# A change to a kernel

A Trainium2 kernel in raw Bass. Each change is traced through the code before it is run; then its result is given, and at the end why.

## The inputs

From the reference program:

~~~python
D_MODEL = 1024
BATCH = 1
SEQ = 256
DEPTH = 2
N_BRANCH = 4
A_HEADS = 4
A_HEAD_DIM = 128
A_WIDTH = A_HEADS * A_HEAD_DIM
IDX_HEADS = 4
IDX_DIM = 64
TOPK_MAX = 256
CB_WIDTH = 512
CB_CONV = 31
CC_WIDTH = 512
CC_CONV = 3
SB_HEADS = 4
SB_HEAD_DIM = 128
SB_WIDTH = SB_HEADS * SB_HEAD_DIM
D_FF = 2816
FFN_CONV = 3
ROPE_THETA = 500000.0
ROT_FRACTION_DIV = 4
BLOCK_Q = 128
NORM_EPS = 1e-6
SPLIT_SIZES = (A_WIDTH, A_WIDTH, A_WIDTH, IDX_HEADS * IDX_DIM, IDX_DIM, IDX_HEADS,
               2 * CB_WIDTH, 3 * CC_WIDTH, 3 * SB_WIDTH, N_BRANCH * D_MODEL)
N_IN = sum(SPLIT_SIZES)
RMS_EPS = 1e-6
Q_BLOCK = 128
MLA_HEADS = 4
MLA_NOPE = 64
MLA_ROPE = 32
MLA_V = 64
MLA_Q_LORA = 256
MLA_KV_LORA = 128
MLA_WIDTH = MLA_HEADS * MLA_V
ROPE_THETA_2 = 10000.0
GDN_HEADS = 4
GDN_DK = 128
GDN_DV = 128
GDN_CONV = 4
GDN_CHUNK = 64
GDN_WIDTH = GDN_HEADS * GDN_DV
MOBA_HEADS = 4
MOBA_DH = 64
MOBA_BLOCK = 256
MOBA_TOPK = 3
MOBA_WIDTH = MOBA_HEADS * MOBA_DH
T5_BUCKETS = 32
def setup_inputs(seed=0):
    out = dict(first_inputs(seed))
    for name, value in second_inputs(seed + 1).items():
        if name != "x":
            out[name + "_2"] = value
    return out
def setup_inputs(seed=0):
    import zlib
    import numpy as np
    out = dict(_drawn_inputs(seed))
    spreads = {}
    factors = {'g_qa': 6.894,
     'g_ka': 6.419,
     'cb_ln_b': 5.441,
     'norm_w_2': 8.0,
     'mla_q_norm_2': 8.0,
     'mla_w_uq_2': 2.901,
     'mla_kv_norm_2': 8.0,
     'gdn_norm_w_2': 8.0,
     't5_table_2': 4.911,
     'final_norm_w_2': 2.782}
    for name, (base, spread) in spreads.items():
        noise = np.random.default_rng([zlib.crc32(name.encode()), seed]).standard_normal(out[name].shape)
        drawn = base * np.exp(spread * noise) if base else spread * noise
        out[name] = __import__('jax').numpy.asarray(drawn.astype(out[name].dtype))
    for name, factor in factors.items():
        out[name] = (out[name] * factor).astype(out[name].dtype)
    return out
~~~

## The kernel

This version passes the check below. Parts that the changes do not touch are left out, as marked.

~~~python
from contextlib import ExitStack
import numpy as np
import concourse.bass as bass
from concourse import mybir
F32 = mybir.dt.float32
F32R = mybir.dt.float32r
I32 = mybir.dt.int32
ALU = mybir.AluOpType
ACT = mybir.ActivationFunctionType
AX = mybir.AxisListType
P = 128
S = 256
D = 1024
# ... lines 14 to 17 left out
PART = 2 * 512
NPART = 4
# ... lines 20 to 38 left out
NCN = _at
MIX_IN = (("glu_b", "chans", 4, 2372), ("glu_a", "chans", 4, 1860), ("idx", "toks", 324, 1536), ("aq", "toks", 512, 0),
          ("ak", "toks", 512, 512), ("av", "toks", 512, 1024), ("sq", "chans", 4, 4420), ("sk", "chans", 4, 4932),
          ("sv", "toks", 512, 5444), ("gc", "chans", 4, 3396), ("xc", "chans", 4, 3908), ("gb", "chans", 4, 2884))
# ... lines 43 to 54 stand in the diff
    return mix0(l) + MIX_PARTS
def two0(l):
    return mix0(L) + l * TWO_PARTS
CONV_TAPS = [[0], [1], [2], [3], [4], [5, 6], [7], [8], [9], [10], [11, 12], [13], [14], [15], [16], [17, 18], [19], [20],
# ... lines 59 to 63 left out
        "indexer": [28, 51, 67, 67, 67, 67, 67, 67, 80, 80, 80, 80, 80, 88, 104, 105, 105, 105, 105, 107],
        "sparse": [42, 42, 42, 59, 78, 85, 85, 94, 101, 102, 109, 121, 135, 140, 146, 149],
        "stick": [100, 105, 107, 113],
        "short": [89, 89, 94, 97],
# ... lines 68 to 79 stand in the diff
    for task, places in plan.items():
        for step, place in enumerate(places):
            out.setdefault(place, []).append((task, step))
    return out
# ... lines 84 to 97 left out
        self.sems, self.table, self.bank, self.left = sems, {}, {}, {}
        self.first = True
# ... lines 100 to 102 left out
    def up(self, name):
        self.count[name] += 1
        return self.sems[name], 1
    def now(self, name):
        return self.sems[name], self.count[name]
    def put(self, name, *key):
        self.table[key] = self.now(name)
    def at(self, *key):
        return self.table.get(key, (None, 0)) if self.first else self.table[key]
# ... lines 112 to 117 left out
SEMS = ("hi.a", "lo.v", "first.p", "second.p", "init.v",
# ... lines 119 to 125 left out
def build(nc, a, out):
    ctx = ExitStack()
    with ctx:
        def sb(name, shape, dt=F32):
            return ctx.enter_context(nc.sbuf_tensor(name, shape, dt))
        def sem(name):
            return ctx.enter_context(nc.semaphore("s_" + name.replace(".", "_")))
        banks = [ctx.enter_context(nc.psum_tensor(f"bank{i}", [P, 512], F32)) for i in range(8)]
        ring = sb("ring", [P, NSLOT, SLOT])
        whi = sb("whi", [P, NPART, PART], F32R)
        wlo = sb("wlo", [P, NPART, PART], F32R)
# ... lines 137 to 140 left out
        hhi, hlo = hboth[:, 0], hboth[:, 1]
# ... lines 142 to 146 left out
        xn = sb("xn", [P, 2, D])
        st = sb("st", [P, 512])
# ... lines 149 to 153 left out
        first = ExitStack()
# ... lines 155 to 158 left out
        second = ExitStack()
        second.enter_context(nc.sbuf_tensor("below", [P, 13312], F32))
# ... lines 161 to 166 left out
        def part2(o, n):
            return w2[:, o:o + n]
# ... lines 169 to 174 left out
        def two(ap):
            return ap.rearrange("p (c s) -> p c s", c=2)
        def paired(ap):
            return ap.rearrange("p (c s) -> p s c", c=2)
        def ordered(ap):
            return ap.rearrange("p (u s c) -> p u c s", c=2, s=P)
# ... lines 181 to 186 left out
        def blocks(ap):
            return ap.rearrange("p (t n) -> p t n", t=2)
        def cols(h):
            return slice(h * P, h * P + P)
# ... lines 191 to 215 left out
        F = [(fhi[:, q], flo[:, q]) for q in range(2)]
        big = part2(0, 8192)
        bufA, bufB, bufC, bufD, bufE, bufF, bufG, bufH, bufI, bufJ = (
            part2(8192 + 1024 * i, 1024) for i in range(10))
        yT = c4(part2(18432, 2048))
        gm = part2(20480, 1536)
        bia = c4(part2(22016, 1024))
        toepB, flipB = bufE[:, :], bufC[:, 896:1024]
        gdp = part2(8192 + 5120, 1036).rearrange("p (r c s) -> p r c s", r=2, c=2)
# ... lines 225 to 231 stand in the diff
        km = [heads(b[:, 384:768]) for b in (bufA, bufB)]
        vm = [bufA[:, 768:1024], bufB[:, 768:1024]]
        lgm = [bufC[:, :], bufD[:, :]]
        cqT = bufE[:, 0:512].rearrange("p (k s) -> p k s", k=2)
        ckT = bufE[:, 512:768]
        qmT, kmT = c4(bufF[:, :]), c4(bufG[:, :])
        cq, ck = c4(gm[:, 0:512]), c4(gm[:, 512:1024])
        cv = blocks(gm[:, 1024:1536])
        xw = blocks(part2(18432, 2048))
        mgs, cgs, zs = c4(big[:, 0:2 * S]), c4(big[:, 2 * S:4 * S]), c4(big[:, 4 * S:8 * S])
        qc, kc, vc = (c4(big[:, o * S:(o + 4) * S]) for o in (8, 12, 16))
        ktk1, ke0 = big[:, 22 * S:24 * S], big[:, 24 * S:26 * S]
        vb = blocks(big[:, 28 * S:32 * S])
# ... lines 245 to 256 left out
        Ut = blocks(flat(qc))
        Sst = [gs[:, h // 2, h % 2] for h in range(4)]
# ... lines 259 to 261 left out
        def cell(n):
            o = cell_at[0]
            cell_at[0] += n
            return st[:, o:o + n]
        def th(ap):
            return ap.rearrange("p (t h) -> p t h", t=2)
        def tflat(ap):
            return ap.rearrange("p t h -> p (t h)")
        bg = st[:, 128:144].rearrange("p (t n) -> p t n", t=2)
        ebn, gv, gc, egc = (th(cell(8)) for _ in range(4))
        edl0, cw1 = (cell(4) for _ in range(2))
        ss, rs = (cell(16).rearrange("p (q t h) -> p q t h", q=2, t=2) for _ in range(2))
        pk, nk, r3 = (th(cell(8)) for _ in range(3))
        ea = cell(4)
        t4a, t4b = th(cell(8)), th(cell(8))
        assert cell_at[0] <= 512
        SEM = {n: sem(n) for n in SEMS}
        DMA = {n: sem("dma_" + n) for n in DMAS}
        s_slot = [sem(f"slot{i}") for i in range(NSLOT)]
        V = Values(SEM)
        up, now, put, at = V.up, V.now, V.put, V.at
# ... lines 283 to 300 left out
        def load(src, cuts):
            for c in cuts:
                parts.append((len(loads),) + c)
            assert src.shape[1] * src.shape[2] <= SLOT
            loads.append((src, src.shape[1], src.shape[2]))
        def load_k8(w, c0, c1):
            for k in (0, 4):
                load(w[:, k:k + 4, c0:c1], [(0, 2, 0, c1 - c0), (2, 4, 0, c1 - c0)])
# ... lines 309 to 312 left out
        for l in range(L):
# ... lines 314 to 316 left out
            for _, bi, name, _ in BRANCHES:
                wo = by_k(a[name][l])
                for hf in range(2):
                    c0 = 5956 + 1024 * bi + 512 * hf
                    load_k8(w, c0, c0 + 512)
                    load(wo[:, :, 512 * hf:512 * hf + 512], [(0, 2, 0, 512), (2, 4, 0, 512)])
# ... lines 323 to 325 left out
            for i in range(6):
                for name in ("w_ffn_gate", "w_ffn_up"):
                    load_k8(by_k(a[name][l]), 512 * i, min(512 * i + 512, FF))
                for i_ in {0: (), 5: (4, 5)}.get(i, (i - 1,)):
                    for k in range(4 * i_, min(4 * i_ + 4, 22), 2):
                        load_wide(by_k(a["w_ffn_down"][l]), k)
# ... lines 332 to 341 stand in the diff
        parts_of = {}
        for j, p_ in enumerate(parts):
            parts_of.setdefault(p_[0], []).append(j)
        def part_raw(j):
            i, k0, k1, c0, c1 = parts[j]
            _, k, n = loads[i]
            return ring[:, i % NSLOT, 0:k * n].rearrange("p (k n) -> p k n", k=k)[:, k0:k1, c0:c1]
        def part_of(buf, j):
            _, k0, k1, c0, c1 = parts[j]
            return buf[:, j % NPART, 0:(k1 - k0) * (c1 - c0)].rearrange("p (k n) -> p k n", k=k1 - k0)
# ... lines 352 to 354 left out
            def take(self, e, kind, *key):
                b = self.turn[kind] % 4 + (4 if kind == "s" else 0)
                self.turn[kind] += 1
                for left in V.left.get(self.held[b], {}).values():
                    e.wait_ge(*left)
                self.held[b], V.bank[key] = key, b
                return banks[b]
        def bank(*key):
            return banks[V.bank.get(key, 0)]
        def leave(name, *key):
            V.left.setdefault(key, {})[name] = now(name)
        def tensor(e):
# ... lines 367 to 371 left out
            def turn(o, i_):
                n = i_.shape[0]
                return e.transpose(o, i_, ident[0:n, 0:n])
            def awake(bk, n):
                for _ in range(n):
                    group(bk[:, 0:P], [(onesb[:, :], onesb[:, :])])
            def low_ready(j):
                e.wait_ge(*at("lo", j))
            def chans(j, held, n, src, k0, opens, closes, mid=None):
                wh, wl = part_of(whi, j), part_of(wlo, j)
                sh, sl = src
                kn = wh.shape[1]
                e.wait_ge(SEM["hi.a"], j + 1)
# ... lines 385 to 390 left out
                done.then_inc(*up("first.p"))
# ... lines 392 to 399 left out
                done.then_inc(*up("second.p"))
            def toks(j, held, n, src, k0, opens, closes, mid=None):
                wh, wl = part_of(whi, j), part_of(wlo, j)
                sh, sl = src
                kn = wh.shape[1]
                e.wait_ge(SEM["hi.a"], j + 1)
                for u in range(2):
                    for k in range(kn):
                        for s_ in (sh, sl):
                            done = e.matmul(held[u][:, 0:n], s_[:, k0 + k, cols(u)], paired(wh[:, k, 0:n]), stop=False,
                                            start=opens and k == 0 and s_ is sh, skip_group_check=True)
                done.then_inc(*up("first.p"))
                if mid:
                    mid()
                low_ready(j)
                for u in range(2):
                    for k in range(kn):
                        done = e.matmul(held[u][:, 0:n], sh[:, k0 + k, cols(u)], paired(wl[:, k, 0:n]), start=False, stop=closes,
                                        skip_group_check=True)
                done.then_inc(*up("second.p"))
            def turn_norm(name, l, tb):
                for g in range(2):
                    bk = ps.take(e, "s", "nT", name, l, tb, g)
                    e.wait_ge(DMA["id"], 16)
                    e.wait_ge(*at("xn", name, l, tb, g))
# ... lines 425 to 428 left out
            def last_pairs(j, acc, pairs, tag, l, following):
                for tb in range(2):
                    for n, ((sh, sl), k0, ready) in enumerate(pairs):
                        for nh in range(2):
                            part = j + 2 * n + nh
                            wh, wl = part_of(whi, part), part_of(wlo, part)
                            if tb == 0:
                                e.wait_ge(SEM["hi.a"], part + 1)
# ... lines 437 to 446 left out
                            else:
                                done.then_inc(*up("first.p"))
# ... lines 449 to 451 left out
                            if tb == 1:
                                done.then_inc(*up("second.p"))
# ... lines 454 to 458 left out
            def chans_first(j, held_of, name, l, mid, after):
                held = []
                def products(i, tb, blocks_):
                    wh = part_of(whi, j + i)
# ... lines 463 to 472 left out
                for i in range(4):
                    e.wait_ge(SEM["hi.a"], j + i + 1)
                    e.wait_ge(*at("hlo", name, l, 0, i // 2))
# ... lines 476 to 479 left out
                for i in range(4):
                    e.wait_ge(*at("hlo", name, l, 1, i // 2))
# ... lines 482 to 484 left out
                    wl = part_of(wlo, j + i)
# ... lines 486 to 633 left out
            hh = (hhi, hlo)
            def mix_p(l):
# ... lines 636 to 638 left out
                def between(j):
                    return lambda: side.run(MIX_AT.get(2 * (j - mix0(l)), ()))
                def behind(j):
                    side.run(MIX_AT.get(2 * (j - mix0(l)) + 1, ()))
                for name, kind, n, _ in MIX_IN:
# ... lines 644 to 648 left out
                    held = [ps.take(e, "s" if name == "glu_a" else "m", name, l, i) for i in range(2)]
# ... lines 650 to 654 left out
                for key, _, name, q in BRANCHES:
                    for hf in range(2):
                        held = [ps.take(e, "m", name, "gate", l, hf, i) for i in range(2)]
# ... lines 658 to 662 left out
                        held = [ps.take(e, "m", name, l, hf, i) for i in range(2)]
# ... lines 664 to 677 left out
            def ffn_p(l):
# ... lines 679 to 688 left out
                for i6 in range(6):
                    n = 4 if i6 < 5 else 2
                    for name in ("gate", "up"):
# ... lines 692 to 697 left out
                        held = [ps.take(e, "m" if i6 else "s", name, l, i6, i) for i in range((n + 1) // 2)]
# ... lines 699 to 708 left out
            def bias_p(l):
                for h in range(4):
                    yield h
                    bk = ps.take(e, "s", "bias", h)
                    e.wait_ge(DMA["bi"], 64)
                    e.wait_ge(DMA["fl"], 16)
# ... lines 715 to 730 stand in the diff
                group(bk[:, 8:12], [(onesb[:, :], gv[:, 0])]).then_inc(*up("decay.p"))
                put("decay.p", "gsum", l)
                yield 3
                for tb in range(2):
# ... lines 735 to 737 left out
                    for h in range(4):
                        done = turn(bk[:, cols(h)], gc[:, tb, h:h + 1].to_broadcast([P, P]))
                    done.then_inc(*up("decay.p"))
# ... lines 741 to 750 left out
            def latent_p(l):
# ... lines 752 to 795 left out
                for tb in range(2):
                    yield 9 + tb
                    if tb == 0:
                        e.wait_ge(*at("cqk", "in", l))
# ... lines 800 to 827 left out
            def others_p(l):
# ... lines 829 to 833 left out
                for tb in range(2):
                    yield 2 + tb
                    bk = ps.take(e, "s", "vT", l, tb)
                    e.wait_ge(*at("vc", l))
                    for h in range(4):
                        done = turn(bk[:, cols(h)], vc[:, h, cols(tb)])
                    done.then_inc(*up("others.p"))
# ... lines 841 to 846 left out
                done.then_inc(*up("others.p"))
                put("others.p", "egT", l)
            def delta_p(l):
                yield 0
                e.wait_ge(*at("kc", l))
# ... lines 852 to 962 left out
            def two_p(l):
                j = two0(l)
                side = Tasks(others=others_p(l), decay=decay_p(l), delta=delta_p(l), latent=latent_p(l),
                             **({"bias": bias_p(l)} if l == 0 else {}))
                def between(j):
                    return lambda: side.run(TWO_AT.get(2 * (j - two0(l)), ()))
                def behind(j):
                    side.run(TWO_AT.get(2 * (j - two0(l)) + 1, ()))
                for name, _, _ in TWO_IN:
# ... lines 972 to 991 stand in the diff
                        for i in range(4):
                            values_and_gate(j, heldv, heldg, 2 * i, i == 0, i == 3, between(j))
# ... lines 994 to 1003 stand in the diff
                            j += 1
                    put("second.p", name, "done", l)
                acc = {}
                for n, c in enumerate(OUT_ORDER):
                    if n == 2:
                        last_pairs(j, acc, [(hh, 2 * c_, ("fin", l, c_)) for c_ in OUT_ORDER[2:]], "two", l,
# ... lines 1010 to 1012 left out
                    src, k0 = {0: (W0, 0), 3: (W3, 0)}.get(c, (hh, 2 * c))
# ... lines 1014 to 1019 left out
            def values_and_gate(j, hv, hg, k0, opens, closes, mid):
                wh, wl = part_of(whi, j), part_of(wlo, j)
                e.wait_ge(SEM["hi.a"], j + 1)
                for half_ in range(2):
# ... lines 1024 to 1034 left out
                    if half_ == 0:
                        done.then_inc(*up("first.p"))
                        mid()
                        low_ready(j)
                done.then_inc(*up("second.p"))
            e.wait_ge(SEM["init.v"], 1)
# ... lines 1041 to 1047 left out
        def scalar(e):
            cut = [0]
            def split_hi(j):
# ... lines 1051 to 1055 left out
                if j >= NPART:
                    e.wait_ge(SEM["first.p"], j - NPART + 1)
                    e.wait_ge(*at("lo", j - NPART))
                e.activation(part_of(whi, j), part_raw(j), ACT.Copy).then_inc(*up("hi.a"))
# ... lines 1060 to 1063 left out
            def square_a(name, l, x_in, tb):
                for nh in range(2):
# ... lines 1066 to 1069 left out
                    e.activation(flat(sgb[:, 2 * nh:2 * nh + 2]), x[:, tb, 512 * nh:512 * nh + 512], ACT.Square, scale=1.0 / 32,
                                 accum_out=st[:, q:q + 1]).then_inc(*up("norm.a"))
                put("norm.a", "xsq", name, l, tb)
            def high_a(name, l, tb, g):
                bk = bank("nT", name, l, tb, g)
                e.wait_ge(*(at("weighed", tb, g) if name == "mix" and l == 0 else at("nT", name, l, tb, g)))
                e.activation(hhi[:, 4 * g:4 * g + 4, cols(tb)], heads(bk[:, :]), ACT.Copy).then_inc(*up("norm.a"))
                put("norm.a", "hhi", name, l, tb, g)
            def scale_a(name, l, src):
# ... lines 1079 to 1081 left out
                e.activation(xn[:, 1, 0:512], src[:, 1, 0:512], ACT.Copy, scale=st[:, 7:8]).then_inc(*up("norm.a"))
# ... lines 1083 to 1110 left out
            def probs_a(name, l, tb, tag, lg, s0):
                g = heads(lg[tb])[:, :, 0:P * (tb + 1)]
                e.wait_ge(*at(tag, "max", l, tb))
                for h in range(4):
                    e.activation(g[:, h], g[:, h], ACT.Exp, bias=st[:, s0 + h:s0 + h + 1],
                                 accum_out=st[:, s0 + 4 + h:s0 + 5 + h]).then_inc(*up(name))
                put(name, tag, "exp", l, tb)
            def probsT_a(name, l, tag, war):
                for tb, kb in ((0, 0), (1, 0), (1, 1)):
# ... lines 1120 to 1123 left out
                    e.activation(pt[tb][kb].rearrange("p h k -> p (h k)"), bk[:, :], ACT.Copy).then_inc(*up(name))
# ... lines 1125 to 1370 left out
            def taps_a(l):
                for i, tag in enumerate(("kc", "qc", "vc")):
                    yield i
                    for p_ in range(2):
                        d2 = flat((kc, qc, vc)[i][:, 2 * p_:2 * p_ + 2])
                        e.wait_ge(*at("taps", l, tag, p_))
                        e.activation(d2, d2, ACT.Silu).then_inc(*up("taps.a"))
                        put("taps.a", tag, "half", l, p_)
                    put("taps.a", tag, l)
            def decay_a(l):
                yield 0
                e.activation(ea, prm("alog", l), ACT.Exp).then_inc(*up("decay.a"))
                e.wait_ge(*at("t4a", l))
                e.activation(t4b, t4a, ACT.Abs).then_inc(*up("decay.a"))
                e.wait_ge(*now("decay.a"))
                e.activation(t4b, t4b, ACT.Exp, scale=-1.0).then_inc(*up("decay.a"))
                e.activation(ebn, bg[:, :, 0:4], ACT.Exp, scale=-1.0).then_inc(*up("decay.a"))
                e.wait_ge(*now("decay.a"))
                e.activation(t4b, t4b, ACT.Ln, bias=1.0).then_inc(*up("decay.a"))
# ... lines 1390 to 1392 left out
                e.activation(egc, gc, ACT.Exp).then_inc(*up("decay.a"))
                put("decay.a", "egc", l)
                e.activation(edl0, edl0, ACT.Exp).then_inc(*up("decay.a"))
                put("decay.a", "edl", l)
                yield 3
                for tb in range(2):
                    e.wait_ge(*at("Dm", "in", l, tb))
                    e.activation(Dm[:, tb], Dm[:, tb], ACT.Exp).then_inc(*up("decay.a"))
                    put("decay.a", "Dm", l, tb)
            def pair_out_a(l, tag, c0):
                for tb in range(2):
                    bk = bank(tag, "out", l, tb)
                    e.wait_ge(*at(tag, "out", l, tb))
                    e.activation(yT[:, c0:c0 + 2, cols(tb)], heads(bk[:, 0:2 * P], 2), ACT.Copy).then_inc(*up("latent.a"))
                    put("latent.a", tag, "out", "in", l, tb)
                    leave("latent.a", tag, "out", l, tb)
            def latent_a(l):
                yield 0
                for tb in range(2):
                    s0 = 16 + 8 * tb
                    e.wait_ge(*at("m0", "in", l, tb))
                    e.activation(mtmp[:, tb, 0:256], m0[:, tb, 0:256], ACT.Square,
                                 accum_out=st[:, s0:s0 + 1]).then_inc(*up("latent.a"))
                    e.activation(bufC[:, 512 + 128 * tb:640 + 128 * tb], m0[:, tb, 256:384], ACT.Square,
                                 accum_out=st[:, s0 + 1:s0 + 2]).then_inc(*up("latent.a"))
# ... lines 1418 to 1426 left out
                e.activation(ckT, bank("ckT", l)[:, 0:S], ACT.Copy, scale=prm("kvn2", l)).then_inc(*up("latent.a"))
                leave("latent.a", "ckT", l)
                put("latent.a", "ckT", "in", l)
                for tb in range(2):
# ... lines 1431 to 1433 left out
                    e.activation(km[tb][:, :, 0:64], kv[:, :, 0:64], ACT.Copy).then_inc(*up("latent.a"))
                    put("latent.a", "km", l, tb)
                    e.activation(heads(vm[tb]), kv[:, :, 64:128], ACT.Copy).then_inc(*up("latent.a"))
                    leave("latent.a", "ukv", l, tb)
                yield 4
                for tb in range(2):
                    for i, dst in enumerate((qmT, kmT)):
                        bk = bank("qmT", l, tb, i)
                        e.wait_ge(*at("qmT", l, tb, i))
                        if tb == 0 and i == 0:
                            e.wait_ge(*at("taps", l, "vc", 1))
                        e.activation(dst[0:96, :, cols(tb)], heads(bk[0:96, :]), ACT.Copy).then_inc(*up("latent.a"))
# ... lines 1446 to 1455 left out
            def squares_a(name, l, src, dst, tag):
                if tag == "qc":
                    e.wait_ge(*at("kc", "sums", l))
# ... lines 1459 to 1465 left out
            def delta_a(l):
                yield 1
                squares_a("delta.a", l, kc, ksq, "kc")
                for lv in range(1, 7):
# ... lines 1470 to 1476 left out
                    e.activation(Mm[r], by64(bank("M", l, lv))[r], ACT.Copy).then_inc(*up("delta.a"))
# ... lines 1478 to 1481 left out
                e.activation(WT[:, :, cols(1)], heads(bank("W", l)[:, :]), ACT.Copy).then_inc(*up("delta.a"))
                leave("delta.a", "W", l)
                put("delta.a", "WT", l)
                for tb in range(2):
# ... lines 1486 to 1490 left out
                    e.activation(o4[:, :, cols(tb)], heads(bk[:, :]), ACT.Copy).then_inc(*up("delta.a"))
                    leave("delta.a", "o", l, tb)
                put("delta.a", "o4", l)
            def outs_a(l):
                for step, c in enumerate(OUT_ORDER):
# ... lines 1496 to 1504 left out
                    e.activation(dst, yT[:, 2 * c:2 * c + 2], ACT.Copy).then_inc(*up("outs.a"))
                    put("outs.a", "fin", "hi", l, c)
            def two_a(l):
# ... lines 1508 to 1512 left out
                side = Tasks(taps=taps_a(l), others=others_a(l), decay=decay_a(l), delta=delta_a(l), latent=latent_a(l),
                             outs=outs_a(l))
                def silu_a(dst, *key):
# ... lines 1516 to 1522 stand in the diff
                        j += 1
                    if name in ("kc", "qc", "vc"):
                        n = ("kc", "qc", "vc").index(name)
                        def last_tap(c, src):
                            wc = 4 * ((4, 0, 8)[n] + c) + 3
                            e.activation(two((kc, qc, vc)[n][:, c]), src, ACT.Copy,
                                         scale=prm("gdn_w", l, wc, wc + 1)).then_inc(*up("two.a"))
                        e.wait_ge(*at(name, "done", l))
                        if name == "kc":
                            e.wait_ge(*at("z4", l))
                            for c in range(4):
                                e.activation(two(gdp[:, c // 2, c % 2, 3:259]), sides(bank(name, l, c))[0],
                                             ACT.Copy).then_inc(*up("two.a"))
                                put("two.a", "kc_high", l, c)
                        for i in range(2):
                            if name == "kc":
# ... lines 1539 to 1543 left out
                            bk = bank(name, l, i)
                            e.wait_ge(*at("taps", l, "kc" if name == "qc" else "qc", i))
                            e.activation(split(gdp[:, i, :, 3:259]), ordered(bk[:, :]), ACT.Copy).then_inc(*up("two.a"))
                            for u in range(2):
# ... lines 1548 to 1558 stand in the diff
                                e.wait_ge(*at(name, "done", l))
                            e.activation(m0[:, tb], bank(name, l, tb)[:, 0:416], ACT.Copy).then_inc(*up("two.a"))
                            put("two.a", "m0", "in", l, tb)
                            leave("two.a", name, l, tb)
                    elif name == "cqk":
                        for i, dst in enumerate((cq, ck)):
                            if i == 0:
                                e.wait_ge(*at(name, "done", l))
                            e.activation(split(dst), ordered(bank(name, l, i)[:, :]), ACT.Copy,
                                         scale=(0.125, 1.0)[i]).then_inc(*up("two.a"))
                            leave("two.a", name, l, i)
                        put("two.a", "cqk", "in", l)
                    elif name == "cvg":
                        for tb in range(2):
                            if tb == 0:
                                e.wait_ge(*at(name, "done", l))
                            e.activation(cv[:, tb], bank("cv", l, tb)[:, 0:256], ACT.Copy).then_inc(*up("two.a"))
# ... lines 1576 to 1612 left out
            for tb in range(2):
                e.wait_ge(*at("xw", tb, 1))
                e.wait_ge(*at("xrs", "out", 0, tb))
                e.activation(xn[:, tb, 512:1024], xw[:, tb, 512:1024], ACT.Copy,
                             scale=st[:, 6 + tb:7 + tb]).then_inc(*up("norm.a"))
                put("norm.a", "y", tb, 1)
                e.wait_ge(*at("y", tb, 1))
                e.dma_start(out[0, tb * P:tb * P + P, 512:1024], xn[:, tb, 512:1024]).then_inc(DMA["out"], 16)
        def vector(e):
            def split_lo(j):
                if j >= len(parts):
                    return
                e.wait_ge(SEM["hi.a"], j + 1)
                if j >= NPART:
                    e.wait_ge(SEM["second.p"], j - NPART + 1)
                e.tensor_tensor(part_of(wlo, j), part_raw(j), part_of(whi, j), ALU.subtract).then_inc(*up("lo.v"))
# ... lines 1629 to 1641 left out
            def sums_v(name, l, tb):
                e.wait_ge(*at("xsq", name, l, tb))
                e.scalar_tensor_tensor(out=st[:, 4 + tb:5 + tb], in0=st[:, 2 * tb:2 * tb + 1], scalar=1e-6,
                                       in1=st[:, 2 * tb + 1:2 * tb + 2], op0=ALU.add, op1=ALU.add).then_inc(*up("norm.v"))
                put("norm.v", "xss", name, l, tb)
            def low_v(name, l, tb, g):
                bk = bank("nT", name, l, tb, g)
                e.wait_ge(*at("hhi", name, l, tb, g))
# ... lines 1650 to 1653 left out
            def scale_v(name, l, tb, g, src):
# ... lines 1655 to 1658 left out
                e.tensor_scalar(xn[:, tb, c], src[:, tb, c], st[:, 6 + tb:7 + tb], None, ALU.mult).then_inc(*up("norm.v"))
# ... lines 1660 to 1682 left out
            def norm_v(name, l, adds, j0):
                def add(tb, nh):
                    add_v(adds[0], adds[3], adds[1], adds[2], tb, nh)
                def weigh(tb, nh):
# ... lines 1687 to 1689 left out
                    e.tensor_tensor(xn[:, tb, c], x[:, tb, c], rowg[:, c], ALU.mult).then_inc(*up("norm.v"))
# ... lines 1691 to 1710 left out
            def rope_v(name, v, nh, hd, cos, sin, tmp):
                x1, x2 = v[:, :, 0:hd], v[:, :, hd:2 * hd]
                c, s_ = bc(cos, [P, nh, hd]), bc(sin, [P, nh, hd])
# ... lines 1714 to 1792 left out
            def conv_v(l):
# ... lines 1794 to 1848 left out
                hi, lo = F[PAIR["yb"]]
# ... lines 1850 to 1909 left out
            def sparse_v(l):
# ... lines 1911 to 1938 left out
                for tb in range(2):
                    e.wait_ge(*at("ya", "hi", l, tb))
                    hi, lo = F[PAIR["ya"]]
# ... lines 1942 to 1945 left out
            def stick_v(l):
# ... lines 1947 to 1955 left out
                for g in range(2):
                    e.wait_ge(*at("yd", "hi", l, g))
                    hi, lo = F[PAIR["yd"]]
# ... lines 1959 to 1962 left out
            def short_v(l):
# ... lines 1964 to 1983 left out
                hi, lo = F[PAIR["yc"]]
                e.tensor_tensor(lo, yc, hi, ALU.subtract).then_inc(*up(name))
                put(name, "yc", l)
            def mix_v(l):
# ... lines 1988 to 2022 left out
                def merged_low(q):
                    e.wait_ge(*at("mhi", l, q))
                    e.tensor_tensor(split(hlo[:, 2 * q:2 * q + 2]), ordered3(mer1[:, 2 * q:2 * q + 2]),
                                    split(hhi[:, 2 * q:2 * q + 2]), ALU.subtract).then_inc(*up("mix.v"))
# ... lines 2027 to 2064 left out
            def ffn_v(l):
# ... lines 2066 to 2068 left out
                for i6 in range(6):
# ... lines 2070 to 2104 left out
                    for i in range(n // 2):
                        y2 = fy[:, 2 * i:2 * i + 2]
                        e.tensor_tensor(split(y2), split(y2), ordered(bank("up", l, i6, i)[:, :]), ALU.mult).then_inc(*up("ffn.v"))
                        leave("ffn.v", "up", l, i6, i)
                        put("ffn.v", "fy", l, i6, i)
                        e.wait_ge(*at("f", "hi", l, i6, i))
# ... lines 2111 to 2124 left out
            def four_taps(l, i, p_):
                tag, dst, c0 = (("kc", kc, 4), ("qc", qc, 0), ("vc", vc, 8))[i]
                last = [at("gdp", l, tag, p_)] * 2
                for k4 in range(3):
                    for u in range(2):
                        c = 2 * p_ + u
                        wv = prm("gdn_w", l, (c0 + c) * 4 + k4, (c0 + c) * 4 + k4 + 1)
                        e.wait_ge(*last[u])
                        e.scalar_tensor_tensor(out=dst[:, c], in0=gdp[:, p_, u, k4:k4 + S], scalar=wv, in1=dst[:, c],
                                               op0=ALU.mult, op1=ALU.add).then_inc(*up("taps.v"))
                        last[u] = now("taps.v")
                put("taps.v", "taps", l, tag, p_)
            def taps_v(l):
                for i in range(3):
                    yield i
                    four_taps(l, i, 1)
# ... lines 2141 to 2150 stand in the diff
                yield 1
                e.wait_ge(*at("ea", l))
                e.scalar_tensor_tensor(out=t4a, in0=t4a, scalar=0.0, in1=t4b, op0=ALU.max, op1=ALU.add).then_inc(*up(name))
                e.wait_ge(*now(name))
                e.scalar_tensor_tensor(out=gv, in0=t4a, scalar=-1.0, in1=bc(ea, [P, 2, 4]), op0=ALU.mult,
# ... lines 2156 to 2174 left out
            def latent_v(l):
# ... lines 2176 to 2191 left out
                for tb in range(2):
# ... lines 2193 to 2205 left out
                    e.tensor_copy(km[tb][:, :, 64:96], bc(m0[:, tb, 384:416], [P, 4, 32])).then_inc(*up(name))
# ... lines 2207 to 2219 left out
            def others_v(l):
                name = "others.v"
                yield 0
                e.wait_ge(*at("qc", "sums", l))
                e.tensor_scalar(tflat(ss[:, 1]), bank("qc", "sums", l)[:, 0:8], 1e-6, None, ALU.add).then_inc(*up(name))
# ... lines 2225 to 2252 left out
            def delta_v(l):
# ... lines 2254 to 2259 left out
                e.wait_ge(*at("kc", "sums", l))
                e.tensor_scalar(tflat(ss[:, 0]), bank("kc", "sums", l)[:, 0:8], 1e-6, None, ALU.add).then_inc(*up(name))
# ... lines 2262 to 2292 left out
                for tb, dst, by in ((0, ke0, edl0), (1, ktk1, cw1)):
                    e.wait_ge(*at("kc", "turned", l, tb))
                    e.tensor_tensor(heads(dst), heads(bank("kc", "turned", l, tb)[:, :]), bc(by, [P, 4, P], 2),
                                    ALU.mult).then_inc(*up(name))
# ... lines 2297 to 2329 left out
                e.tensor_copy(gs, bank("dS", l)[:, :].rearrange("p (t a d) -> p t a d", t=2, a=2)).then_inc(*up(name))
# ... lines 2331 to 2367 left out
            def outs_v(l):
                for step, c in enumerate(OUT_ORDER):
                    yield step
                    y2 = yT[:, 2 * c:2 * c + 2]
                    if c in (1, 2):
                        hi, lo = hhi[:, 2 * c:2 * c + 2], hlo[:, 2 * c:2 * c + 2]
                    else:
# ... lines 2375 to 2377 left out
                        e.tensor_tensor(y2, y2, g, ALU.mult).then_inc(*up("outs.v"))
                        put("outs.v", tag, "gated", l)
                    e.wait_ge(*at("fin", "hi", l, c))
                    e.tensor_tensor(lo, y2, hi, ALU.subtract).then_inc(*up("outs.v"))
                    put("outs.v", "fin", l, c)
            def two_v(l):
                e.memset(gdp[:, :, :, 0:3], 0.0).then_inc(*up("two.v"))
                put("two.v", "z4", l)
                j = two0(l)
# ... lines 2387 to 2393 stand in the diff
                        j += 1
                    if name == "kc":
                        for c in range(4):
# ... lines 2397 to 2401 left out
                    if name in ("kc", "qc", "vc"):
                        four_taps(l, ("kc", "qc", "vc").index(name), 0)
# ... lines 2404 to 2445 left out
        def gpsimd(e):
# ... lines 2447 to 2510 left out
            e.wait_ge(SEM["init.v"], 2)
# ... lines 2512 to 2519 left out
        def sync(e):
# ... lines 2521 to 2540 left out
            for tb in range(2):
                e.wait_ge(*at("y", tb, 0))
                e.dma_start(out[0, tb * P:tb * P + P, 0:512], xn[:, tb, 0:512]).then_inc(DMA["out"], 16)
# ... lines 2544 to 2547 left out
        V.first = False
# ... lines 2549 to 2567 left out
    def put(name, m):
        o, w = CN[name]
        c[0:m.shape[0], o:o + w] = m
# ... lines 2571 to 2598 left out
    return c, oh, np.ascontiguousarray(np.eye(P, dtype=np.float32)[::-1])
def pack_params(a):
    cols = []
# ... lines 2602 to 2618 left out
def in_pairs(w, *blocks):
    w = w.copy()
    for c0, n in blocks:
        b = w[..., c0:c0 + n]
        w[..., c0:c0 + n] = b.reshape(*b.shape[:-1], n // 2, 2).swapaxes(-1, -2).reshape(b.shape)
    return w
BIGS = ["x", "w_in", "w_oa", "w_ob", "w_oc", "w_od", "w_merge", "w_ffn_gate", "w_ffn_up", "w_ffn_down",
        "w_in_2", "mla_w_uq_2", "mla_w_ukv_2", "w_out_2", "t5_table_2"]
def kernel(**inputs):
    import concourse.bacc as bacc
    from concourse.bass_utils import run_bass_kernel_spmd
# ... lines 2630 to 2636 stand in the diff
    feed["final_w"] = np.ascontiguousarray(np.broadcast_to(h["final_norm_w_2"][None, :], (P, D)))
    feed["params"], feed["gains"] = pack_params(h)
    rows = np.stack([h["g_ffn"][0], h["g_mix"][1], h["g_ffn"][1], h["norm_w_2"][0], h["norm_w_2"][1]])
    feed["norm_rows"] = np.ascontiguousarray(np.broadcast_to(rows[:, None, :], (len(NORMS), P, D)))
    feed["consts"], feed["onehot"], feed["flip"] = shape_constants()
    nc = bacc.Bacc("TRN2", target_bir_lowering=False, num_devices=1)
    a, arrays = {}, {}
    for n, v in feed.items():
# ... lines 2645 to 2654 left out
~~~

## The check

Each version is built for the chip and then run in the instruction-level simulator with its race detector on. The run must end, and the outputs must be finite and agree with the reference within bounds. A version can fail by a data race, a semaphore race, a deadlock, NaN or inf, wrong values, a read of memory that it has not written, or a refusal by the build. The simulator fills memory that was never written with NaN and refuses most reads of bytes that still belong to an earlier tile.

## Change 1, to the kernel above

~~~diff
--- before.py
+++ after.py
@@ -43,12 +43,12 @@
 BRANCHES = (("yc", 2, "w_oc", 0), ("yd", 3, "w_od", 1), ("ya", 0, "w_oa", 0), ("yb", 1, "w_ob", 1))
 PAIR = {_key: _q for _key, _, _, _q in BRANCHES}
 BEFORE = {BRANCHES[_n + 2][0]: BRANCHES[_n][2] for _n in range(2)}
-TWO_IN = (("kc", 1184, 1696), ("ba", 2720, 2728), ("qc", 672, 1184), ("m0", 0, 416), ("vc", 1696, 2208),
-          ("cqk", 2728, 3240), ("cvg", 3240, 3752), ("mg", 416, 672), ("z", 2208, 2720))
+TWO_IN = (("kc", 1192, 1704), ("m0", 0, 424), ("qc", 680, 1192), ("vc", 1704, 2216),
+          ("cqk", 2728, 3240), ("cvg", 3240, 3752), ("mg", 424, 680), ("z", 2216, 2728))
 OUT_ORDER = (0, 3, 1, 2)
 MIX_PARTS = 48 + 4 * 12 + 8
 FFN_PARTS = 70
-TWO_PARTS = 41
+TWO_PARTS = 40
 def mix0(l):
     return l * (MIX_PARTS + FFN_PARTS)
 def ffn0(l):
@@ -68,12 +68,12 @@
 }
 TWO_PLAN = {
         "bias": [5, 5, 5, 6],
-        "taps": [12, 20, 34],
-        "others": [28, 34, 41, 41, 53],
-        "decay": [10, 10, 11, 12],
-        "delta": [17, 18, 20, 20, 30, 30, 36, 37, 39, 41, 43, 46, 46, 48, 48, 50, 51, 52, 53, 54, 55, 62, 65, 66, 66],
-        "latent": [26, 29, 30, 34, 36, 37, 39, 43, 46, 53, 54, 65, 66],
-        "outs": [58, 66, 71, 71],
+        "taps": [12, 26, 32],
+        "others": [31, 34, 39, 39, 51],
+        "decay": [16, 16, 20, 22],
+        "delta": [26, 27, 29, 29, 32, 32, 35, 36, 37, 39, 41, 44, 44, 46, 46, 48, 49, 50, 51, 52, 53, 60, 63, 64, 64],
+        "latent": [18, 23, 25, 28, 34, 35, 37, 41, 44, 51, 52, 63, 64],
+        "outs": [56, 64, 69, 69],
 }
 def by_place(plan):
     out = {}
@@ -225,7 +225,6 @@
         wuq = bufD[:, 0:768].rearrange("p (k n) -> p k n", k=2)
         wukv = bufC[:, 0:512]
         gs = xn[:, :, 736:992].rearrange("p t (a d) -> p t a d", a=2)
-        rows8 = part2(23040, S)[0:8]
         m0 = xn[:, :, 0:416]
         mtmp = xn[:, :, 416:1024]
         qm = [heads(b[:, 0:384]) for b in (bufA, bufB)]
@@ -332,10 +331,7 @@
         for l in range(L):
             w = by_k(a["w_in_2"][l])
             for name, c0, c1 in TWO_IN:
-                if name == "ba":
-                    load(w[:, :, c0:c1], [(0, 8, 0, 8)])
-                else:
-                    load_k8(w, c0, c1)
+                load_k8(w, c0, c1)
             for i in OUT_ORDER:
                 load_wide(by_k(a["w_out_2"][l]), 2 * i)
         assert len(parts) == two0(L)
@@ -715,16 +711,8 @@
                     group(bk[:, 0:S], [(flipB, toepB[:, h * S:(h + 1) * S])]).then_inc(*up("bias.p"))
                     put("bias.p", "bias", h)
             def decay_p(l):
-                yield 0
-                bk = ps.take(e, "s", "bg", l)
-                e.wait_ge(*at("rows8", l))
-                for tb in range(2):
-                    done = turn(bk[:, 8 * tb:8 * tb + 8], rows8[:, cols(tb)])
-                done.then_inc(*up("decay.p"))
-                put("decay.p", "bg", l)
                 yield 2
                 bk = ps.take(e, "s", "gsum", l)
-                awake(bk, 6)
                 e.wait_ge(*at("gv", l))
                 for tb in range(2):
                     group(bk[:, 4 * tb:4 * tb + 4], [(con("tri"), gv[:, tb])])
@@ -972,20 +960,6 @@
                     if name == "kc":
                         chans_first(j, lambda u: ps.take(e, "m", name, l, u), "two", l, between, behind)
                         j += 4
-                    elif name == "ba":
-                        bk = ps.take(e, "s", name, l)
-                        wh, wl = part_of(whi, j), part_of(wlo, j)
-                        e.wait_ge(SEM["hi.a"], j + 1)
-                        for k in range(8):
-                            for s_ in (hhi, hlo):
-                                done = e.matmul(bk[0:8, 0:S], wh[:, k, :], paired(s_[:, k, :]),
-                                                start=k == 0 and s_ is hhi, stop=False)
-                        done.then_inc(*up("first.p"))
-                        low_ready(j)
-                        for k in range(8):
-                            done = e.matmul(bk[0:8, 0:S], wl[:, k, :], paired(hhi[:, k, :]), start=False, stop=k == 7)
-                        done.then_inc(*up("second.p"))
-                        j += 1
                     elif name == "cvg":
                         heldv = [ps.take(e, "m", "cv", l, i) for i in range(2)]
                         heldg = ps.take(e, "m", "cg", l)
@@ -994,10 +968,10 @@
                             behind(j)
                             j += 1
                     else:
-                        held = [ps.take(e, "m", name, l, i) for i in range(1 if name == "mg" else 2)]
+                        held = [ps.take(e, "s" if name == "m0" else "m", name, l, i) for i in range(1 if name == "mg" else 2)]
                         for i in range(4):
                             if name == "m0":
-                                toks(j, held, 416, hh, 2 * i, i == 0, i == 3, between(j))
+                                toks(j, held, 424, hh, 2 * i, i == 0, i == 3, between(j))
                             else:
                                 chans(j, held, 2 * len(held), hh, 2 * i, i == 0, i == 3, between(j))
                             behind(j)
@@ -1516,7 +1490,7 @@
                     e.activation(split(dst), ordered(bank(*key)[:, :]), ACT.Silu).then_inc(*up("two.a"))
                     leave("two.a", *key)
                 for n, (name, _, _) in enumerate(TWO_IN):
-                    for i in range(1 if name == "ba" else 4):
+                    for i in range(4):
                         side.run(TWO_AT.get(2 * (j - two0(l)), ()))
                         split_to(j + 4)
                         side.run(TWO_AT.get(2 * (j - two0(l)) + 1, ()))
@@ -1548,11 +1522,6 @@
                                 last_tap(2 * i + u, ordered(bk[:, :])[:, u])
                             put("two.a", "gdp", l, name, i)
                             leave("two.a", name, l, i)
-                    elif name == "ba":
-                        e.wait_ge(*at(name, "done", l))
-                        e.activation(two(rows8), ordered(bank(name, l)[0:8, 0:S])[:, 0], ACT.Copy).then_inc(*up("two.a"))
-                        put("two.a", "rows8", l)
-                        leave("two.a", name, l)
                     elif name == "m0":
                         for tb in range(2):
                             if tb == 0:
@@ -2141,10 +2110,11 @@
             def decay_v(l):
                 name = "decay.v"
                 yield 0
-                e.wait_ge(*at("bg", l))
-                e.tensor_copy(bg, blocks(bank("bg", l)[:, 0:16])).then_inc(*up(name))
+                e.wait_ge(*at("m0", "done", l))
+                for tb in range(2):
+                    e.tensor_copy(bg[:, tb], bank("m0", l, tb)[:, 416:424]).then_inc(*up(name))
+                    leave(name, "m0", l, tb)
                 put(name, "bg", "in", l)
-                leave(name, "bg", l)
                 e.wait_ge(*now(name))
                 e.tensor_tensor(t4a, bg[:, :, 4:8], bc(prm("dtb", l), [P, 2, 4]), ALU.add).then_inc(*up(name))
                 put(name, "t4a", l)
@@ -2387,7 +2357,7 @@
                 side = Tasks(taps=taps_v(l), others=others_v(l), decay=decay_v(l), delta=delta_v(l), latent=latent_v(l),
                              outs=outs_v(l), **({"bias": bias_v(l)} if l == 0 else {}))
                 for name, _, _ in TWO_IN:
-                    for i in range(1 if name == "ba" else 4):
+                    for i in range(4):
                         side.run(TWO_AT.get(2 * (j - two0(l)), ()))
                         split_to(j + 4)
                         side.run(TWO_AT.get(2 * (j - two0(l)) + 1, ()))
@@ -2630,7 +2600,9 @@
     h = {k: np.asarray(v) for k, v in inputs.items()}
     feed = {n: np.ascontiguousarray(h[n]) for n in BIGS}
     feed["w_in"] = in_pairs(feed["w_in"], *((c0, n) for _, kind, n, c0 in MIX_IN if kind == "toks"))
-    feed["w_in_2"] = in_pairs(feed["w_in_2"], (0, 416), (3240, 256))
+    w = feed["w_in_2"]
+    feed["w_in_2"] = in_pairs(np.concatenate([w[..., 0:416], w[..., 2720:2728], w[..., 416:2720], w[..., 2728:]], -1),
+                              (0, 424), (3240, 256))
     for n in ("w_merge", "w_ffn_down", "w_out_2"):
         feed[n] = in_pairs(feed[n], (0, 512), (512, 512))
     feed["pos"] = np.ascontiguousarray(h["positions"][0].reshape(2, P).T)
~~~

### Trace

1. Hunks in order.
 - `TWO_IN`: "ba" goes, "m0" becomes (0, 424) and moves second, and the qc, vc, kc, mg and z columns shift by 8. `TWO_PARTS` goes from 41 to 40.
 - `TWO_PLAN`: new places for every task except bias.
 - `rows8` (SBUF, w2 at 23040) is deleted.
 - The loader drops its 8-column case.
 - `decay_p` drops step 0, bank "bg" and `awake`.
 - `two_p` drops the "ba" matmuls. "m0" takes "s" banks, with n = 424.
 - `two_a` and `two_v` loop 4 parts for every name. The "ba" copy to `rows8` is gone.
 - `decay_v` step 0 now reads columns 416:424 of the two "m0" banks and leaves them under `decay.v`.
 - The host reorders `w_in_2`.

2. Part count. The nine names become eight of 4 parts, which is 32. `two0` advances by `TWO_PARTS` = 40, so the four `load_wide` calls must yield 8. The old count was 8*4+1+8 = 41, so they do yield 8. The assertion `len(parts) == two0(L)` fits.

3. Host columns. The new order is old 0:416, old 2720:2728, old 416:2720, then 2728 on. Old mg 416:672 lands at 424:680, qc 672:1184 at 680:1192, kc at 1192:1704, vc 1696:2208 at 1704:2216, and z at 2216:2728. Columns from 2728 are unmoved, so cqk, cvg and the pair block (3240, 256) stay. `in_pairs` on (0, 424) stores 212 even columns and then 212 odd ones. `paired(wh[:, k, 0:n])` with n = 424 reads c*212+s for each s, which restores the order. Bank column 416+i is therefore old column 2720+i. This needs n in `toks` to equal the loaded width, and 424 equals 424.

4. Sizes. `load_k8` sends 4*424 = 1696 elements, below the 4*512 other names already load. A part is 2*424 = 848, and `PART` is 1024. The output is 424 fp32, 1696 bytes, inside one 2 KiB bank. The Trainium skill's PSUM page limits a matmul output to one bank, so it is legal.

5. Does `bg` get the same tokens as before? The old route computed [8, 256] and transposed each `cols(tb)`. The new one copies `held[tb]`, whose stationary is `s_[:, k0 + k, cols(u)]`, tokens tb*128 on. The destination `bg[:, tb]` is [128, 8], and so is the source. Later reads still take `bg[:, :, 0:4]` for `ebn` and 4:8 for `t4a`. The values are the same quantities in the same high and low products.

6. Generator steps. `decay_p` now starts at `yield 2`. `delta_a` starts at `yield 1`, so skipping absent steps is already normal. The `Tasks` body is left out.

7. First trips in the new plan. kc is parts 0 to 3 (places 0-7) and m0 is parts 4 to 7 (8-15). qc is 8 to 11 (16-23) and vc 12 to 15 (24-31). The decay steps sit at 16, 16, 20 and 22.
 - Vector at 16 waits on m0 "done", which TensorE increments at the end of part 7.
 - Scalar reaches place 16 after its two m0 copies, then waits on `t4a`, which vector produces in step 0. Vector step 1 waits on `ea`, supplied by scalar step 0.
 - TensorE waits on `gv` at 20. No edge points back to a TensorE step at or after 20, apart from part splits four ahead. For part 8, `low_ready(8)` needs a split that vector issued before place 16.
 No cycle appears.

8. Taps. Step 0 at 12 follows kc. Step 1 at 26 follows qc, whose copies come after place 23. Step 2 at 32 follows vc, whose copies come after 31. The qc copies into `gdp` wait on taps "kc", given by `four_taps` for kc and by place 12. The vc copies wait on taps "qc", with its half 1 at 26, before the end of place 31. All producers come earlier in their own queues.

9. Latent moves up: 18, 23, 25, 28, 34. Step 0 squares m0, which the scalar copy wrote after part 7. `qmT` lies on bufF, which `gdp` also uses. Its write in step 4, place 34, waits on `at("taps", l, "vc", 1)`, and vector issues those taps at 32. `cqT` and `ckT` lie on bufE over `toepB`; the bias matmuls reading that are at places 5-6 on TensorE, ahead of the products that feed latent. Vector and scalar writes to km, vm and the other aliases rest partly on lines left out.

10. "s" bank rotation. m0 takes two of banks 4-7 at place 8. The bias tasks end at 6, and no TensorE side task is planned from 8 to 15, so no other "s" take falls inside the open m0 accumulation. Does a later take wait for both readers? `V.left[key]` is a dictionary by name, so it holds `two.a` from the copy and `decay.v` from `leave(name, "m0", l, tb)`. `take` waits on every value. For tb = 0 the recorded value is the count after that copy. The release is complete.

11. SBUF reuse. `t4a` follows `e.wait_ge(*now(name))`, so vector sees its own `bg` writes complete. Scalar reads `bg` only after `t4a`, which completes later on the same semaphore. In layer 1 the `bg` overwrite follows m0 "done" of that layer, far behind the layer 0 readers. No surviving printed line names `rows8`, "bg" as a bank, or "ba".

12. Two engines on one bank. After m0 "done", scalar executes `e.activation(m0[:, tb], bank(name, l, tb)[:, 0:416], ACT.Copy)` and vector executes `e.tensor_copy(bg[:, tb], bank("m0", l, tb)[:, 416:424])`. Both wait on the same event and nothing orders them. The Trainium skill's PSUM page says ScalarE and VectorE reads of one bank and quadrant at once collide on silicon, even in disjoint columns. Is that a failure under this check? Both accesses are reads of finished data, and no bytes conflict. An overlap-based race detector has no write to pair. Whether the simulator also counts read against read on a bank is not shown. This stays the live risk.

13. Removed waits. The dropped blocks carried `hi.a` and `lo` waits for part 4 only, and `toks` issues its own for every part. `first.p` and `second.p` still rise once per part, so `j - NPART + 1` still matches. Removing `awake` removes only dummy products in the gsum bank. The following groups start that bank themselves.

14. Weighing. Columns, part counts, bank releases and task order all hold in the printed lines. The riskiest new access is vector's read of the m0 banks. Its data is closed by `e.wait_ge(*at("m0", "done", l))` and its release by `leave(name, "m0", l, tb)`. The unordered scalar read beside it could be reported as a bank conflict, and hidden aliases under the new latent schedule could race. The forecast is a pass, with B as the main alternative.

Verdict before the run: it passes the check (chance of passing: 62 in 100).

### Result

The version failed with a data race.

~~~text
PsumBankConflict: PSUM bank conflict (core 0): DVE READ(bank7) and the earlier Activation READ(bank7) both use PSUM bank 7, partitions 0-31, and nothing orders them: the earlier instruction is Activation instruction #688 and engine DVE is only synchronized with Activation instructions through #687.
Prior Instruction I-13288 : ACT Activation wait:S[s_second_p]>=356 out=[dt.float32@xn_set:[[2048, 128], [1, 416]]] in=[dt.float32@bank7_set:[[512, 128], [1, 416]], 0, 1, 0] func=ActivationFunctionType.Copy  update:S[s_two_a]++1
Current Instruction I-16860 : DVE TensorCopy wait:S[s_second_p]>=356 out=[dt.float32@st_set+128:[[512, 128], [1, 8]]] in=[dt.float32@bank7_set+416:[[512, 128], [1, 8]]]  update:S[s_decay_v]++1
~~~

## Trying a fix

Step 12 found it. ACT #688 copies bank7 columns 0:416 into `m0`; the DVE copy into `st_set+128` reads 416:424. Both only wait on `s_second_p` >= 356, which is 348 + 8. Each `tb` needs DVE ordered behind `put("two.a", "m0", "in", l, tb)`.

~~~diff
--- before.py
+++ after.py
@@ -2113,4 +2113,5 @@
                 e.wait_ge(*at("m0", "done", l))
                 for tb in range(2):
+                    e.wait_ge(*at("m0", "in", l, tb))
                     e.tensor_copy(bg[:, tb], bank("m0", l, tb)[:, 416:424]).then_inc(*up(name))
                     leave(name, "m0", l, tb)
~~~

Each vector read of an m0 bank now follows the scalar copy of that same bank, so both banks are covered. Scalar issues these copies before its place 16 and before it waits on `t4a`, so the new edge closes no cycle. Counts and space stay unchanged. The main risk is a second fault hidden by the first, most likely an alias under the earlier latent places that rests on left-out lines. Chance of passing: 71 in 100.

The patched version passed the check.

The run confirms that the added wait removes the conflict and that none of the feared hidden faults shows in the check; the patched version was not run on a chip. The patch cures the fault. It waits bank by bank, so the first vector read does not wait for scalar's copy of the second bank. The rest of the change stands.

## Why change 1 failed

Two engines may not use one PSUM bank and quadrant unordered, even to read disjoint columns; the check and the Trainium skill's PSUM page agree. Before the change scalar alone read the m0 and "ba" banks, and vector alone the "bg" bank.

On a chip, overlapping reads would be harmed: that page measured a collision error, status 1004, and mostly wrong data for colliding ScalarE and VectorE reads. Nothing orders the two here, so overlap is not ruled out, though not run on a chip.

The trace in hindsight. Step 12 found the exact pair and cited the page, then discounted it with "An overlap-based race detector has no write to pair." That assumed a detector that compares bytes and needs a write. The run reported two unordered reads of one bank, as the page would have it.

Step 14 then ranked a certain missing order as a mere risk and called the data closed by `e.wait_ge(*at("m0", "done", l))`. The data is indeed closed by that line, since it orders vector after TensorE, but it does not order vector after scalar. The patched version keeps it and adds the wait on scalar's copy.

Step 13 is also incomplete. The removed blocks carried more than the `hi.a` and `lo` waits: `at("rows8", l)`, `at("bg", l)` and the "ba" "done" wait went too.

Step 10's release check is right, but it covers only the next taker of the bank, not the two readers against each other.

To carry over. When a change makes a second engine read or write a PSUM bank in a quadrant that another engine also uses, look for an order between the two accesses themselves, by one wait or a chain of waits. A common wait on the producer does not order them, and disjoint columns or read-only access do not excuse them.
